# A change to a kernel

A Trainium2 kernel in Tile. Each change is traced through the code before it is run; then its result is given, and at the end why.

## The inputs

From the reference program:

~~~python
D_MODEL = 1024
BATCH = 1
SEQ = 2048
DEPTH = 1
CHUNK = 64
QBLOCK = 128
HEAD_DIM = 64
MIX_WIDTH = D_MODEL
A_HEADS = 4
A_WIDTH = A_HEADS * 2 * HEAD_DIM
B_HEADS = 8
B_WIDTH = B_HEADS * HEAD_DIM
IN_WIDTH = 6 * 512
D_FF = ((8 * D_MODEL // 3 + 255) // 256) * 256
PLE_DIM = 256
ROPE_THETA = 10000.0
LN_EPS = 1e-5
DEEPNORM_ALPHA = (2.0 * DEPTH) ** 0.25
DEEPNORM_BETA = (8.0 * DEPTH) ** -0.25
kernel_name = "hymba_diff_stickbreak_deepnorm_encoder"
_first_inputs = setup_inputs
_narrow_inputs = setup_inputs
~~~

The reference program's inputs, by name, type and shape:

~~~text
x: float32 [1, 2048, 1024]
p: float32 [1, 1, 2048, 256]
ln_emb_g: float32 [1024]
ln_emb_b: float32 [1024]
w_in: float32 [1, 1024, 3072]
lam_q1: float32 [1, 64]
lam_k1: float32 [1, 64]
lam_q2: float32 [1, 64]
lam_k2: float32 [1, 64]
subln_g: float32 [1, 128]
w_out: float32 [1, 1024, 1024]
ln1_g: float32 [1, 1024]
ln1_b: float32 [1, 1024]
w_ffn_gate: float32 [1, 1024, 2816]
w_ffn_up: float32 [1, 1024, 2816]
w_ffn_down: float32 [1, 2816, 1024]
ln2_g: float32 [1, 1024]
ln2_b: float32 [1, 1024]
w_ple_gate: float32 [1, 1024, 1024]
b_ple_gate: float32 [1, 1024]
w_ple_proj: float32 [1, 256, 1024]
ln3_g: float32 [1, 1024]
ln3_b: float32 [1, 1024]
~~~

## The kernel

This version passes the check below.

~~~python
import math
from contextlib import ExitStack
import numpy as np
import concourse.bass as bass
import concourse.tile as tile
from concourse import mybir
from concourse.masks import make_identity
F32 = mybir.dt.float32
F32R = mybir.dt.float32r
BF16 = mybir.dt.bfloat16
AF = mybir.ActivationFunctionType
ALU = mybir.AluOpType
AX = mybir.AxisListType
PSUM = bass.MemoryType.PSUM
DRAM = bass.MemoryType.DRAM
S = 2048
D = 1024
KT = D // 128
FF = 2816
NF = FF // 128
PLE = 256
TG = 512
NTG = S // TG
EPS = 1e-5
ALPHA = 2.0 ** 0.25
NEG = -1e30
LAM_INIT = 0.8 - 0.6 * math.exp(-0.3 * 0)
RS = 2.0 ** -11
def trunk(tc, ctx, a, out):
    nc = tc.nc
    vec, act, pe, pool, sync = nc.vector, nc.scalar, nc.tensor, nc.gpsimd, nc.sync
    def f(t):
        return t.bitcast(F32)
    const = ctx.enter_context(tc.tile_pool(name="const", bufs=1))
    dram = ctx.enter_context(tc.tile_pool(name="scratch", bufs=1, space=DRAM))
    h0_d = dram.tile([S, D], F32, name="h0_d")
    qA_d = dram.tile([8, 2, 64, S], F32, name="qA_d")
    kA_d = dram.tile([8, 2, 64, S], F32, name="kA_d")
    qB_d = dram.tile([8, 2, 64, S], F32, name="qB_d")
    kB_d = dram.tile([8, 2, 64, S], F32, name="kB_d")
    vA_d = dram.tile([S, 4, 2, 128], F32, name="vA_d")
    vB_d = dram.tile([S, 8, 2, 64], F32, name="vB_d")
    mix_d = dram.tile([KT, 128, S], F32, name="mix_d")
    hT_d = dram.tile([NTG, KT, 128, 2, TG], F32, name="hT_d")
    ident = const.tile([128, 128], F32, name="ident")
    make_identity(nc, ident)
    identb = const.tile([128, 128], BF16, name="identb")
    vec.tensor_copy(identb, ident)
    maskA = const.tile([128, 64], BF16, name="maskA")
    pool.memset(maskA, 0.0)
    pool.memset(maskA[0:64], NEG)
    maskB = const.tile([128, 128], BF16, name="maskB")
    pool.memset(maskB, 0.0)
    pool.affine_select(out=maskB, in_=maskB, pattern=[[-1, 128]], base=-1, channel_multiplier=1,
                       compare_op=ALU.is_ge, fill=NEG)
    mhalf = const.tile([128, 4], F32, name="mhalf")
    pool.memset(mhalf, -0.5)
    epst = const.tile([128, 1], F32, name="epst")
    pool.memset(epst, EPS)
    ones = const.tile([128, 128], F32, name="ones")
    pool.memset(ones, 1.0)
    neglam = const.tile([128, 1], F32, name="neglam")
    gs2 = const.tile([128, 1], F32, name="gs2")
    with tc.tile_pool(name="lamp", bufs=1) as lp:
        lam = lp.tile([128, 4, 64], F32, name="lam")
        for j, n in enumerate(("lam_q1", "lam_k1", "lam_q2", "lam_k2")):
            sync.dma_start(out=lam[:, j], in_=a[n].to_broadcast([128, 64]))
        pr = lp.tile([128, 2, 64], F32, name="pr")
        vec.tensor_tensor(out=pr, in0=lam[:, 0:4:2], in1=lam[:, 1:4:2], op=ALU.mult)
        sm = lp.tile([128, 2], F32, name="sm")
        vec.tensor_reduce(out=sm, in_=pr, axis=AX.X, op=ALU.add)
        ee = lp.tile([128, 2], F32, name="ee")
        act.activation(out=ee, in_=sm, func=AF.Exp)
        vec.tensor_tensor(out=neglam, in0=ee[:, 1:2], in1=ee[:, 0:1], op=ALU.subtract)
        vec.tensor_scalar(out=neglam, in0=neglam, scalar1=-LAM_INIT, scalar2=None, op0=ALU.add)
        gcol = lp.tile([128, 1], F32, name="gcol")
        sync.dma_start(out=gcol, in_=a["subln_g"])
        vec.tensor_scalar(out=gs2, in0=gcol, scalar1=(1.0 - LAM_INIT) * RS, scalar2=None, op0=ALU.mult)
    def mm3(ps, lh, ll, rh, rl, first, last):
        pe.matmul(ps, lh, rh, start=first, stop=False)
        pe.matmul(ps, lh, rl, start=False, stop=False)
        pe.matmul(ps, ll, rh, start=False, stop=last)
    def split(src, hi, lo, lo_eng=None, scale=None, early=0):
        if early:
            with tc.high_priority(early):
                return split(src, hi, lo, lo_eng, scale)
        if scale is None:
            act.activation(out=hi, in_=src, func=AF.Copy)
            (lo_eng or vec).tensor_tensor(out=lo, in0=src, in1=f(hi), op=ALU.subtract)
        else:
            act.activation(out=hi, in_=src, func=AF.Copy, scale=scale)
            (lo_eng or vec).scalar_tensor_tensor(out=lo, in0=src, scalar=scale, in1=f(hi),
                                                 op0=ALU.mult, op1=ALU.subtract)
    def load_gb(gp, *names):
        res = []
        for name in names:
            hs = []
            for i in range(2):
                t = gp.tile([128, 512], F32, name="gb", tag="gb")
                sync.dma_start(out=t, in_=a[name][:, 512 * i:512 * i + 512].to_broadcast([128, 512]))
                hs.append(t)
            res.append(hs)
        return res
    def layer_norm(sp, src, dst, g, b):
        st = sp.tile([128, 2, 6], F32, name="st", tag="st")
        for j in range(2):
            vec.bn_stats(out=st[:, j], in_=src[:, 512 * j:512 * j + 512])
        mv = sp.tile([128, 2], F32, name="mv", tag="mv")
        vec.bn_aggr(out=mv, in_=st)
        rstd = sp.tile([128, 2], F32, name="rstd", tag="rstd")
        pool.tensor_tensor(out=rstd[:, 1:2], in0=mv[:, 1:2], in1=epst, op=ALU.add)
        pool.tensor_tensor(out=rstd[:, 0:1], in0=rstd[:, 1:2], in1=mhalf[:, 0:1], op=ALU.pow)
        hs = [slice(0, 512), slice(512, 1024)]
        for j in range(2):
            vec.scalar_tensor_tensor(out=src[:, hs[j]], in0=src[:, hs[j]], scalar=mv[:, 0:1], in1=g[j],
                                     op0=ALU.subtract, op1=ALU.mult)
        for j in range(2):
            vec.scalar_tensor_tensor(out=dst[:, hs[j]], in0=src[:, hs[j]], scalar=rstd[:, 0:1], in1=b[j],
                                     op0=ALU.mult, op1=ALU.add)
    def to_T(tp, tag, hp, src_tiles, res):
        for k in range(KT):
            ps = tp.tile([128, TG], F32, name="ps", tag=tag)
            for j in range(4):
                pe.transpose(ps[:, 128 * j:128 * j + 128], src_tiles[j][:, 128 * k:128 * k + 128], ident)
            t = hp.tile([128, 2, TG], F32R, name="hT", tag="hT")
            split(ps, t[:, 0], t[:, 1])
            res.append(t)
            yield 0.44
    def load_w(wp, src, tag="w", bufs=None):
        n = src.shape[-1]
        raw = wp.tile([128, n], F32, name="raw", tag="raw", bufs=3)
        sync.dma_start(out=raw, in_=src)
        w = wp.tile([128, 2, n], F32R, name="w", tag=tag, bufs=bufs)
        split(raw, w[:, 0], w[:, 1], lo_eng=pool)
        return w
    def drain(g):
        for _ in g:
            pass
    def merge(*streams):
        drain(merged(*streams))
    def merged(*streams):
        st = [[x[0], float(x[1]), 0.0, x[2] if len(x) > 2 else 0.0] for x in streams]
        while st:
            s = min(st, key=lambda s: s[3] + (1 - s[3]) * s[2] / s[1])
            try:
                cost = next(s[0])
                s[2] += cost
                yield cost
            except StopIteration:
                st.remove(s)
    def advance(g, cost):
        for c in g:
            cost -= c
            if cost <= 0:
                break
    def w_cols(wp, w0, n, tag="w"):
        return [load_w(wp, a["w_in"][128 * k:128 * k + 128, w0:w0 + n], tag) for k in range(KT)]
    def project(c, hT, tg, wp, op, pp, js=None, ws=None):
        c0 = tg * TG
        if c in (0, 1):
            cs = op.tile([128, 2, TG], F32, name="cs", tag="cs", bufs=1)
            sync.dma_start(out=cs[:, 0], in_=a["cos"][:, c0:c0 + TG])
            sync.dma_start(out=cs[:, 1], in_=a["sin"][:, c0:c0 + TG])
            dst = qA_d if c == 0 else kA_d
            for j in js:
                ws = ws or w_cols(wp, 512 * c + 256 * j, 256)
                ps = []
                for hf in range(2):
                    p_ = pp.tile([128, TG], F32, name="pj", tag="pj")
                    m0 = 128 * hf
                    for k in range(KT):
                        mm3(p_, ws[k][:, 0, m0:m0 + 128], ws[k][:, 1, m0:m0 + 128],
                            hT[k][:, 0], hT[k][:, 1], k == 0, k == KT - 1)
                        yield 0.65
                    ps.append(p_)
                t = [op.tile([128, 2, TG], F32, name=f"rt{i}", tag="hl") for i in range(2)]
                for i in range(2):
                    vec.tensor_tensor(out=t[i][:, 0], in0=ps[i], in1=cs[:, i], op=ALU.mult)
                    vec.tensor_tensor(out=t[1 - i][:, 1], in0=ps[i], in1=cs[:, 1 - i], op=ALU.mult)
                pool.tensor_tensor(out=t[0][:, 0], in0=t[0][:, 0], in1=t[1][:, 0], op=ALU.subtract)
                pool.tensor_tensor(out=t[0][:, 1], in0=t[0][:, 1], in1=t[1][:, 1], op=ALU.add)
                for hf in range(2):
                    hl = op.tile([128, 2, TG], F32R, name="hl", tag="hl")
                    split(t[0][:, hf], hl[:, 0], hl[:, 1], scale=0.125 if c == 0 else None)
                    for s in range(2):
                        sync.dma_start(out=dst[4 * j:4 * j + 4, s, 32 * hf:32 * hf + 32, c0:c0 + TG],
                                       in_=f(hl[:, s]))
            return
        ws = ws or w_cols(wp, 512 * c, 512)
        if c in (3, 4):
            dst = qB_d if c == 3 else kB_d
            for m in range(4):
                p_ = pp.tile([128, TG], F32, name="pj", tag="pj")
                for k in range(KT):
                    mm3(p_, ws[k][:, 0, 128 * m:128 * m + 128], ws[k][:, 1, 128 * m:128 * m + 128],
                        hT[k][:, 0], hT[k][:, 1], k == 0, k == KT - 1)
                    yield 0.65
                hl = op.tile([128, 2, TG], F32R, name="hl", tag="hl")
                split(p_, hl[:, 0], hl[:, 1], scale=0.125 if c == 3 else None)
                for s in range(2):
                    sync.dma_start(out=dst[2 * m:2 * m + 2, s, :, c0:c0 + TG], in_=f(hl[:, s]))
        else:
            nh, hd = (4, 128) if c == 2 else (8, 64)
            dst = vA_d if c == 2 else vB_d
            for j in range(4):
                p_ = pp.tile([128, 512], F32, name="pj", tag="pj")
                t0 = 128 * j
                for k in range(KT):
                    mm3(p_, hT[k][:, 0, t0:t0 + 128], hT[k][:, 1, t0:t0 + 128],
                        ws[k][:, 0], ws[k][:, 1], k == 0, k == KT - 1)
                    yield 0.65
                hl = op.tile([128, nh, 2, hd], F32R, name="hl", tag="hl")
                split(p_.rearrange("p (h e) -> p h e", h=nh), hl[:, :, 0], hl[:, :, 1])
                sync.dma_start(out=dst[c0 + t0:c0 + t0 + 128], in_=f(hl))
    def stage_embed():
        with ExitStack() as es:
            pl = lambda n, bufs, **kw: es.enter_context(tc.tile_pool(name=n, bufs=bufs, reuse_waits="tile", **kw))
            hp, xp, sp, gp = pl("p_h", 16), pl("p_x", 2), pl("p_s", 4), pl("p_g", 4)
            wp, op = pl("p_w1", 8), pl("p_o1", 6)
            tp, pp = pl("p_tp", 2, space=PSUM), pl("p_pp", 6, space=PSUM)
            gb = []
            def embed(tg):
                tiles = []
                for j in range(4):
                    r0 = tg * TG + j * 128
                    ht = xp.tile([128, D], F32, name="ht", tag="ht", bufs=6)
                    sync.dma_start(out=ht, in_=a["x"][r0:r0 + 128])
                    if not gb:
                        gb.extend(load_gb(gp, "ln_emb_g", "ln_emb_b"))
                    layer_norm(sp, ht, ht, *gb)
                    sync.dma_start(out=h0_d[r0:r0 + 128], in_=ht)
                    tiles.append(ht)
                return tiles
            wres = {}
            def chunks(tg, hT, cs):
                for c in cs:
                    if c not in wres:
                        wres[c] = w_cols(wp, 512 * c, 512 if c == 2 else 256, f"w{c}")
                    yield from project(c, hT, tg, wp, op, pp, (0,), wres[c])
            def turn(tg, tiles, hT):
                yield from to_T(tp, "tp", hp, tiles, hT)
                for k in range(KT):
                    sync.dma_start(out=hT_d[tg, k], in_=f(hT[k]))
            hT = []
            drain(turn(0, embed(0), hT))
            for tg in range(NTG):
                if tg + 1 < NTG:
                    tiles = embed(tg + 1)
                drain(chunks(tg, hT, (0, 1)))
                nxt = []
                if tg + 1 < NTG:
                    merge((chunks(tg, hT, (2,)), 20.8), (turn(tg + 1, tiles, nxt), 3.5))
                else:
                    drain(chunks(tg, hT, (2,)))
                hT = nxt
    QG = 256
    HP = 200
    def heads_a(need, kp, ep, wp, sp, op, sc, tp, vp):
        pend = tail = nt = None
        for h in range(4):
            yield from need(h)
            kts = [[None] * 4 for _ in range(2)]
            vts = [None] * 4
            for qg in range(S // QG):
                box = []
                cs = 4 * (qg * 2 + 1.5) * 128 * 2 / 2400 + 0.2
                gens = [(scores_a(h, qg, kts, vts, box, kp, ep, sp, sc), cs)]
                if pend is not None:
                    gens.append(pend)
                if tail is not None:
                    gens.append((tail_a(*tail, sp, op, tp), 1.0, 0.1))
                yield from merged(*gens)
                tail = nt
                nt = []
                pend = (sums_a(h, qg, box, nt, wp, op, tp, vp), (qg + 1) * 1.07, 0.25)
        yield from pend[0]
        yield from tail_a(*tail, sp, op, tp)
        yield from tail_a(*nt, sp, op, tp)
    def scores_a(h, qg, kts, vts, box, kp, ep, sp, sc):
        q0 = qg * QG
        kb = q0 // 512
        if q0 % 512 == 0:
            for m in range(2):
                kt = kp.tile([128, 512], F32R, name="kt", tag="kt", bufs=8)
                sync.dma_start(out=f(kt), in_=kA_d[2 * h + m, :, :, 512 * kb:512 * kb + 512]
                               .rearrange("s d t -> (s d) t"))
                kts[m][kb] = kt
            vt = kp.tile([128, 4, 2, 128], F32R, name="vt", tag="vt", bufs=5)
            sync.dma_start(out=f(vt), in_=vA_d[512 * kb:512 * kb + 512, h]
                           .rearrange("(t p) s e -> p t s e", p=128))
            vts[kb] = vt
        qts = []
        for m in range(2):
            qt = kp.tile([128, 2, QG], F32R, name="qt", tag="qt", bufs=4)
            for r in range(2):
                sync.dma_start(out=f(qt[64 * r:64 * r + 64]),
                               in_=qA_d[2 * h + m, :, :, q0:q0 + QG].rearrange("s d t -> d s t"))
            qts.append(qt)
        ws = []
        l0s = sp.tile([128, 2], F32, name="l0s", tag="l0s")
        for t in range(2):
            nk = q0 + 128 * (t + 1)
            es_, ls = [], []
            for m in range(2):
                e = ep.tile([128, S], F32, name=f"e{m}", tag=f"e{m}", bufs=4 if m == 0 else 2)
                parts = [(k0, min(512, nk - k0)) for k0 in range(0, nk, 512)]
                np_ = len(parts)
                mx = sp.tile([128, 4], F32, name="mx", tag="mx")
                for i, (k0, w) in enumerate(parts):
                    ps = sc.tile([128, 512], F32, name="ps", tag="sc")
                    diag = i == np_ - 1
                    ks = kts[m][i][:, :w]
                    pe.matmul(ps[:, :w], qts[m][:, 0, 128 * t:128 * t + 128], ks, start=True, stop=False)
                    pe.matmul(ps[:, :w], qts[m][:, 1, 128 * t:128 * t + 128], ks, start=False, stop=not diag)
                    if diag:
                        pe.matmul(ps[:, w - 64:w], identb, maskA, start=False, stop=True)
                    vec.tensor_scalar(out=e[:, k0:k0 + w], in0=ps[:, :w], scalar1=-1.0,
                                      scalar2=mx[:, i - 1:i] if i else 3.0e38, op0=ALU.mult, op1=ALU.min,
                                      accum_out=mx[:, i:i + 1])
                    yield w * 2 / 2400
                l = sp.tile([128, 3], F32, name="l", tag="l")
                es2 = list(range(0, nk, 1024))
                for i, k0 in enumerate(es2):
                    ks = slice(k0, min(nk, k0 + 1024))
                    act.activation(out=e[:, ks], in_=e[:, ks], func=AF.Exp, scale=-1.0,
                                   bias=mx[:, np_ - 1:np_], accum_out=l[:, i:i + 1])
                if len(es2) > 1:
                    vec.tensor_tensor(out=l[:, 2:3], in0=l[:, 0:1], in1=l[:, 1:2], op=ALU.add)
                    l = l[:, 2:3]
                else:
                    l = l[:, 0:1]
                es_.append(e)
                ls.append(l)
            r = sp.tile([128, 1], F32, name="r", tag="r")
            vec.reciprocal(out=r, in_=ls[1])
            vec.scalar_tensor_tensor(out=r, in0=ls[0], scalar=neglam, in1=r,
                                     op0=ALU.mult, op1=ALU.mult)
            vec.tensor_scalar(out=l0s[:, t:t + 1], in0=ls[0], scalar1=RS, scalar2=None, op0=ALU.mult)
            for k0 in range(0, nk, 1024):
                ks = slice(k0, min(nk, k0 + 1024))
                vec.scalar_tensor_tensor(out=es_[0][:, ks], in0=es_[1][:, ks], scalar=r,
                                          in1=es_[0][:, ks], op0=ALU.mult, op1=ALU.add)
            ws.append(es_[0])
        box.extend((ws, l0s, list(vts)))
    def sums_a(h, qg, box, tail, wp, op, tp, vp):
        q0 = qg * QG
        ws, l0s, vts = box
        av = vp.tile([128, QG], F32, name="av", tag="av")
        last = q0 // 128 + 1
        def turned(i):
            ps = tp.tile([128, 2, QG], F32, name="pt", tag="tp")
            wt = wp.tile([128, 2, 2, QG], F32R, name="wt", tag="wt")
            for u in range(2):
                for j in range(2):
                    if i + u <= q0 // 128 + j:
                        pe.transpose(ps[:, u, 128 * j:128 * j + 128],
                                     ws[j][:, 128 * (i + u):128 * (i + u) + 128], ident)
            if i + 1 < last:
                split(ps, wt[:, 0], wt[:, 1], early=HP)
            else:
                split(ps[:, 0], wt[:, 0, 0], wt[:, 1, 0], early=HP)
                split(ps[:, 1, 128:], wt[:, 0, 1, 128:], wt[:, 1, 1, 128:], early=HP)
            return wt
        wt = turned(0)
        yield 0.45
        for i in range(0, last + 1, 2):
            nx = turned(i + 2) if i + 2 <= last else None
            for u in range(2):
                c0 = 128 if i + u == last else 0
                v = vts[(i + u) // 4]
                mm3(av[:, c0:], v[:, (i + u) % 4, 0], v[:, (i + u) % 4, 1],
                    wt[:, 0, u, c0:], wt[:, 1, u, c0:], i + u == 0, i + u == last)
            wt = nx
            yield 1.07 if i + 2 <= last else 0.64
        y = op.tile([128, QG], F32, name="y", tag="y", bufs=2)
        act.activation(out=y, in_=av, func=AF.Copy)
        sq = op.tile([128, QG], F32, name="sq", tag="sq")
        act.activation(out=sq, in_=av, func=AF.Square, scale=RS)
        tail.extend((h, q0, y, sq, l0s))
    def tail_a(h, q0, y, sq, l0s, sp, op, tp):
        ss = tp.tile([128, 2], F32, name="ss", tag="tp")
        for t in range(2):
            pe.matmul(ss[:, t:t + 1], sq[:, 128 * t:128 * t + 128], ones[:, 0:1], start=True, stop=True)
        le = sp.tile([128, 2], F32, name="le", tag="le")
        vec.scalar_tensor_tensor(out=le, in0=l0s, scalar=EPS, in1=l0s, op0=ALU.mult, op1=ALU.mult)
        den = sp.tile([128, 2], F32, name="den", tag="den")
        vec.scalar_tensor_tensor(out=den, in0=ss, scalar=1.0 / 128.0, in1=le, op0=ALU.mult, op1=ALU.add)
        rst = sp.tile([128, 2], F32, name="rst", tag="rst")
        pool.tensor_tensor(out=rst, in0=den, in1=mhalf[:, 0:2], op=ALU.pow)
        dg = op.tile([128, QG], F32, name="dg", tag="dg")
        for t in range(2):
            vec.tensor_scalar(out=dg[:, 128 * t:128 * t + 128], in0=ident, scalar1=rst[:, t:t + 1],
                              scalar2=None, op0=ALU.mult)
        yield 0.5
        rb = tp.tile([128, QG], F32, name="rb", tag="tp")
        pe.matmul(rb, ones, dg, start=True, stop=True)
        mo = op.tile([128, QG], F32, name="mo", tag="mo")
        vec.scalar_tensor_tensor(out=mo, in0=y, scalar=gs2, in1=rb, op0=ALU.mult, op1=ALU.mult)
        sync.dma_start(out=mix_d[h, :, q0:q0 + QG], in_=mo)
        yield 0.4
    rot = [0]
    def group_b(tg, ep, oms, sp, kp, wp, op, sc, tp, vp):
        q0 = tg * TG
        blocks = [(h, c, sub) for h in range(8) for c in range(tg, -1, -1) for sub in range(2)]
        st = {}
        def scores(blk, u):
            h, c, sub = blk
            if sub == 0 and u == 0:
                if c == tg:
                    qt = kp.tile([128, 2, TG], F32R, name="qt", tag="qt", bufs=2)
                    for r in range(2):
                        sync.dma_start(out=f(qt[64 * r:64 * r + 64]),
                                       in_=qB_d[h, :, :, q0:q0 + TG].rearrange("s d t -> d s t"))
                    cy = sp.tile([128, 4], F32, name="cy", tag="cy") if tg else None
                    st["q"] = qt, cy
                kt = kp.tile([128, 512], F32R, name="kt", tag="kt", bufs=2)
                sync.dma_start(out=f(kt), in_=kB_d[h, :, :, 512 * c:512 * c + 512].rearrange("s d t -> (s d) t"))
                vt = kp.tile([128, 4, 2, 64], F32R, name="vt", tag="vt", bufs=3)
                sync.dma_start(out=f(vt), in_=vB_d[512 * c:512 * c + 512, h].rearrange("(t p) s e -> p t s e", p=128))
                st["k"] = kt, vt
            qt, cy = st["q"]
            kt, vt = st["k"]
            if u == 0:
                st[blk] = [], vt
            t = 2 * sub + u
            diag = c == tg
            w = 128 * (t + 1) if diag else 512
            ps = sc.tile([128, 512], F32, name="ps", tag="sc")
            pe.matmul(ps[:, :w], qt[:, 0, 128 * t:128 * t + 128], kt[:, :w], start=True, stop=False)
            pe.matmul(ps[:, :w], qt[:, 1, 128 * t:128 * t + 128], kt[:, :w], start=False, stop=not diag)
            if diag:
                pe.matmul(ps[:, w - 128:w], identb, maskB, start=False, stop=True)
            om = oms[rot[0] % len(oms)]
            rot[0] += 1
            be = ep.tile([128, 512], F32, name="be", tag="be", bufs=6)
            pr = ep.tile([128, 513], F32, name="pr", tag="pr", bufs=2)
            act.activation(out=om[:, 512 - w:512], in_=ps[:, :w], func=AF.Sigmoid, scale=-1.0)
            act.activation(out=be[:, :w], in_=ps[:, :w], func=AF.Sigmoid)
            rev = om[:, 512:511 - w if w < 512 else None:-1]
            vec.tensor_tensor_scan(out=pr[:, w::-1], data0=rev, data1=rev,
                                   initial=1.0 if diag else cy[:, t:t + 1], op0=ALU.mult, op1=ALU.bypass)
            if c:
                vec.tensor_copy(out=cy[:, t:t + 1], in_=pr[:, 0:1])
            pool.tensor_tensor(out=be[:, :w], in0=be[:, :w], in1=pr[:, 1:w + 1], op=ALU.mult)
            st[blk][0].append(be)
            return w * 2 / 2400
        def turned(blk, p):
            h, c, sub = blk
            ws, vt = st[blk]
            pt = tp.tile([128, 2, 256], F32, name="pt", tag="tp")
            wt = wp.tile([128, 2, 2, 256], F32R, name="wt", tag="wt")
            cut = c == tg and p == sub
            for u in range(2):
                for j in range(u if cut else 0, 2):
                    i = 2 * p + u
                    pe.transpose(pt[:, u, 128 * j:128 * j + 128], ws[j][:, 128 * i:128 * i + 128], ident)
            if cut:
                split(pt[:, 0], wt[:, 0, 0], wt[:, 1, 0])
                split(pt[:, 1, 128:], wt[:, 0, 1, 128:], wt[:, 1, 1, 128:])
            else:
                split(pt, wt[:, 0], wt[:, 1])
            return wt, cut
        def sums(blk, p, wt, cut):
            h, c, sub = blk
            vt = st[blk][1]
            if c == tg and sub == 0 and p == 0:
                st["av"] = vp.tile([128, TG], F32, name="av", tag="av")
            av = st["av"]
            for u in range(2):
                i = 2 * p + u
                c0 = 128 if cut and u else 0
                o = av[:, 256 * sub + c0:256 * sub + 256]
                vs = vt[:, i].rearrange("p s e -> p (s e)")
                pe.matmul(o, vs, wt[:, 0, u, c0:], start=c == tg and sub == 0 and i == 0, stop=False)
                pe.matmul(o, vs, wt[:, 1, u, c0:], start=False, stop=c == 0 and sub == 1 and i == pairs(blk) * 2 - 1)
        def pairs(blk):
            return blk[2] + 1 if blk[1] == tg else 2
        def finish(h):
            av = st["av"]
            y = op.tile([64, TG], F32, name="yb", tag="y")
            act.activation(out=y, in_=av[64:128], func=AF.Copy)
            mo = op.tile([64, TG], F32, name="mob", tag="mo")
            vec.tensor_tensor(out=mo, in0=av[0:64], in1=y, op=ALU.add)
            r0 = 64 * (h % 2)
            sync.dma_start(out=mix_d[4 + h // 2, r0:r0 + 64, q0:q0 + TG], in_=mo)
        steps = [(blk, p) for blk in blocks for p in range(pairs(blk))]
        after = dict(zip(blocks, blocks[1:]))
        yield scores(blocks[0], 0)
        yield scores(blocks[0], 1)
        yield scores(blocks[1], 0)
        wt = turned(*steps[0])
        yield 0.44
        for n, (blk, p) in enumerate(steps):
            first, last = p == 0, p == pairs(blk) - 1
            nb = after.get(blk)
            if first and nb:
                yield scores(nb, 1)
            if last and nb and nb in after:
                yield scores(after[nb], 0)
            nx = turned(*steps[n + 1]) if n + 1 < len(steps) else None
            sums(blk, p, *wt)
            wt = nx
            yield 0.87
            if last and blk[1] == 0 and blk[2] == 1:
                finish(blk[0])
    def cost_b(tg):
        n = 8 * (tg * 4 * 512 + 1280)
        return n * 2 / 2400 + 8 * (tg * 4 + 3) * 0.87
    def dense(b_of):
        with ExitStack() as es:
            pl = lambda n, bufs, **kw: es.enter_context(tc.tile_pool(name=n, bufs=bufs, reuse_waits="tile", **kw))
            fp, w1, gp, sp, op = pl("d_f", 4), pl("d_w1", 4), pl("d_g", 4), pl("d_s", 4), pl("d_o", 2)
            tk, wp, hp = pl("d_t", 8), pl("d_w2", 5), pl("d_h", 12)
            gu, acc = pl("d_gu", 2, space=PSUM), pl("d_acc", 2, space=PSUM)
            def mixT(tg):
                res = []
                for k in range(KT):
                    raw = wp.tile([128, TG], F32, name="mraw", tag="raw", bufs=3)
                    sync.dma_start(out=raw, in_=mix_d[k, :, tg * TG:tg * TG + TG])
                    t = hp.tile([128, 2, TG], F32R, name="mT", tag="hT")
                    split(raw, t[:, 0], t[:, 1])
                    res.append(t)
                return res
            def part(lhs, ws, j):
                ps = acc.tile([128, 512], F32, name="acc", tag="acc")
                n = len(ws)
                for i in range(n):
                    l = lhs[i]
                    mm3(ps, l[:, 0, 128 * j:128 * j + 128], l[:, 1, 128 * j:128 * j + 128],
                        ws[i][:, 0], ws[i][:, 1], i == 0, i == n - 1)
                    yield 0.65
                return ps
            def w_tiles(name, ks, fh):
                return [load_w(wp, a[name][128 * k:128 * k + 128, 512 * fh:512 * fh + 512]) for k in ks]
            def add_to(s, ps, first):
                if first:
                    vec.scalar_tensor_tensor(out=s, in0=s, scalar=ALPHA, in1=ps, op0=ALU.mult, op1=ALU.add)
                else:
                    vec.tensor_tensor(out=s, in0=s, in1=ps, op=ALU.add)
            def out_proj(tg, ht, mT):
                load_h0(tg, ht)
                for p in range(2):
                    yield from out_part(p, ht, mT)
                drain(norm(ht, "ln1"))
            def load_h0(tg, ht):
                for j in range(4):
                    t = tk.tile([128, D], F32, name="tok", tag="tok")
                    r0 = tg * TG + 128 * j
                    sync.dma_start(out=t, in_=h0_d[r0:r0 + 128])
                    ht.append(t)
            def out_both(ht, mT):
                for p in range(2):
                    yield from out_part(p, ht, mT)
            def out_part(p, ht, mT):
                ks = range(4 * p, 4 * p + 4)
                for fh in range(2):
                    ws = w_tiles("w_out", ks, fh)
                    for j in range(4):
                        ps = yield from part([mT[k] for k in ks], ws, j)
                        add_to(ht[j][:, 512 * fh:512 * fh + 512], ps, p == 0)
            def norm(ht, name):
                g, b = load_gb(gp, name + "_g", name + "_b")
                for j in range(4):
                    layer_norm(sp, ht[j], ht[j], g, b)
                    yield 1.0
            def normed_T(ht, name, hT):
                yield from norm(ht, name)
                yield 2.0
                yield from to_T(acc, "acc", hp, ht, hT)
            def gate_up(m, hT):
                pss = []
                for name in ("w_ffn_gate", "w_ffn_up"):
                    ps = gu.tile([128, TG], F32, name="gu", tag="gu")
                    for kh in range(2):
                        raw = w1.tile([128, 4, 128], F32, name="w1r", tag="w1r", bufs=2)
                        sync.dma_start(out=raw, in_=a[name][m, :, 4 * kh:4 * kh + 4])
                        w = w1.tile([128, 2, 4, 128], F32R, name="w1", tag="w1")
                        split(raw, w[:, 0], w[:, 1], lo_eng=pool)
                        for k in range(4):
                            kk = 4 * kh + k
                            mm3(ps, w[:, 0, k], w[:, 1, k], hT[kk][:, 0], hT[kk][:, 1], kk == 0, kk == KT - 1)
                            yield 0.65
                    pss.append(ps)
                sg = op.tile([128, TG], F32, name="sg", tag="sg")
                act.activation(out=sg, in_=pss[0], func=AF.Sigmoid)
                vec.tensor_tensor(out=sg, in0=sg, in1=pss[0], op=ALU.mult)
                vec.tensor_tensor(out=sg, in0=sg, in1=pss[1], op=ALU.mult)
                ft = fp.tile([128, 2, TG], F32R, name="ft", tag="ft")
                split(sg, ft[:, 0], ft[:, 1])
                return ft
            PF = 3
            parts = [list(range(m, min(m + PF, NF))) for m in range(0, NF, PF)]
            def ffn(h1, hT, fts, p0, p1):
                for p, ms in list(enumerate(parts))[p0:p1]:
                    for m in ms + [ms[-1] + 1]:
                        if m < NF and m not in fts:
                            fts[m] = yield from gate_up(m, hT)
                    for fh in range(2):
                        ws = w_tiles("w_ffn_down", ms, fh)
                        for j in range(4):
                            ps = yield from part([fts[m] for m in ms], ws, j)
                            add_to(h1[j][:, 512 * fh:512 * fh + 512], ps, p == 0)
            def embedded(tg, use):
                pT = []
                for k in range(2):
                    raw = wp.tile([128, TG], F32, name="praw", tag="raw", bufs=3)
                    sync.dma_start(out=raw, in_=a["pT"][128 * k:128 * k + 128, tg * TG:tg * TG + TG])
                    t = hp.tile([128, 2, TG], F32R, name="pT", tag="hT")
                    split(raw, t[:, 0], t[:, 1])
                    pT.append(t)
                for fh in range(2):
                    ws = w_tiles("w_ple_proj", range(2), fh)
                    for j in range(4):
                        ps = yield from part(pT, ws, j)
                        use(j, slice(512 * fh, 512 * fh + 512), ps)
            def ple(tg, h2, hT, es_=None):
                bg, = load_gb(gp, "b_ple_gate")
                gts = [fp.tile([128, D], F32, name="gt", tag="ft") for _ in range(4)]
                def gated(j, fs, e):
                    vec.tensor_tensor(out=gts[j][:, fs], in0=gts[j][:, fs], in1=e, op=ALU.mult)
                    add_to(h2[j][:, fs], gts[j][:, fs], True)
                for p in range(2):
                    ks = range(4 * p, 4 * p + 4)
                    for fh in range(2):
                        fs = slice(512 * fh, 512 * fh + 512)
                        ws = w_tiles("w_ple_gate", ks, fh)
                        for j in range(4):
                            ps = yield from part([hT[k] for k in ks], ws, j)
                            vec.tensor_tensor(out=gts[j][:, fs], in0=gts[j][:, fs] if p else bg[fh], in1=ps,
                                              op=ALU.add)
                            if p:
                                act.activation(out=gts[j][:, fs], in_=gts[j][:, fs], func=AF.Sigmoid)
                                if es_:
                                    gated(j, fs, es_[j][:, fs])
                if not es_:
                    yield from embedded(tg, gated)
                drain(norm(h2, "ln3"))
                for j in range(4):
                    r0 = tg * TG + 128 * j
                    sync.dma_start(out=out[r0:r0 + 128], in_=h2[j])
            h1, hT = [], []
            drain(out_proj(0, h1, mixT(0)))
            drain(to_T(acc, "acc", hp, h1, hT))
            for tg in range(1, NTG):
                drain(b_of(tg))
            for tg in range(NTG):
                more = tg + 1 < NTG
                drain(ffn(h1, hT, {}, 0, len(parts)))
                h2, h1, h2T, hT = h1, [], [], []
                if more:
                    mT = mixT(tg + 1)
                    load_h0(tg + 1, h1)
                    merge((out_both(h1, mT), 41.6), (normed_T(h2, "ln2", h2T), 9.5))
                    merge((ple(tg, h2, h2T), 52.0), (normed_T(h1, "ln1", hT), 9.5))
                else:
                    es_ = [tk.tile([128, D], F32, name="e", tag="tok") for _ in range(4)]
                    def keep(j, fs, ps):
                        act.activation(out=es_[j][:, fs], in_=ps, func=AF.Copy)
                    drain(norm(h2, "ln2"))
                    drain(embedded(tg, keep))
                    drain(to_T(acc, "acc", hp, h2, h2T))
                    drain(ple(tg, h2, h2T, es_))
    with ExitStack() as pes:
        stage_embed()
        wp = pes.enter_context(tc.tile_pool(name="p_w", bufs=9, reuse_waits="tile"))
        op = pes.enter_context(tc.tile_pool(name="p_o", bufs=5, reuse_waits="tile"))
        hp = pes.enter_context(tc.tile_pool(name="q_h", bufs=8, reuse_waits="tile"))
        def filler(tg, cs, pp):
            hT = []
            for k in range(KT):
                t = hp.tile([128, 2, TG], F32R, name="hTq", tag="hT")
                sync.dma_start(out=f(t), in_=hT_d[tg, k])
                hT.append(t)
            for c in cs:
                yield from project(c, hT, tg, wp, op, pp, (1,))
        with ExitStack() as es:
            pl = lambda n, bufs, **kw: es.enter_context(tc.tile_pool(name=n, bufs=bufs, reuse_waits="tile", **kw))
            kp, ep, ap_, sp, aop = pl("a_k", 2), pl("a_e", 1), pl("a_w", 2), pl("a_s", 6), pl("a_o", 1)
            pp = pl("a_pp", 2, space=PSUM)
            sc, tp, vp = pl("a_sc", 3, space=PSUM), pl("a_tp", 2, space=PSUM), pl("a_vp", 1, space=PSUM)
            left = [0]
            def fill():
                for tg in range(4):
                    yield from filler(tg, (0, 1), pp)
                left[0] = 1
                for tg in range(3):
                    yield from filler(tg, (3, 4, 5), pp)
            fg = fill()
            def need(h):
                if h == 2:
                    while not left[0]:
                        yield next(fg)
            with tc.manual_schedule(engines={mybir.EngineType.PE}):
                merge((heads_a(need, kp, ep, ap_, sp, aop, sc, tp, vp), 8 * 17408 * 2 / 2400 + 4 * 36 * 1.07 + 32),
                      (fg, 83.2 + 3 * 62.4))
        bes = ExitStack()
        pl = lambda n, bufs, **kw: bes.enter_context(
            tc.tile_pool(name=n, bufs=bufs, reuse_waits="tile", side="right", **kw))
        kp, ep, ap_, sp, aop, cp = pl("b_k", 2), pl("b_e", 1), pl("b_w", 2), pl("b_s", 3), pl("b_o", 1), pl("b_c", 1)
        oms = []
        for i in range(2):
            om = cp.tile([128, 513], F32, name=f"om{i}")
            pool.memset(om[:, 512:513], 1.0)
            oms.append(om)
        def b_of(tg):
            return group_b(tg, ep, oms, sp, kp, ap_, aop, sc, tp, vp)
        with ExitStack() as es:
            pl0 = lambda n, bufs: es.enter_context(tc.tile_pool(name=n, bufs=bufs, space=PSUM, reuse_waits="tile"))
            sc, tp, vp, pp = pl0("b0_sc", 3), pl0("b0_tp", 2), pl0("b0_vp", 1), pl0("b_pp", 2)
            drain(b_of(0))
            drain(filler(3, (3, 4, 5), pp))
        sc, tp, vp = pl("b_sc", 2, space=PSUM), pl("b_tp", 1, space=PSUM), pl("b_vp", 1, space=PSUM)
    dense(b_of)
    bes.close()
_ORDER = ["x", "pT", "ln_emb_g", "ln_emb_b", "w_in", "cos", "sin", "lam_q1", "lam_k1", "lam_q2", "lam_k2",
          "subln_g", "w_out", "ln1_g", "ln1_b", "w_ffn_gate", "w_ffn_up", "w_ffn_down", "ln2_g", "ln2_b",
          "w_ple_gate", "b_ple_gate", "w_ple_proj", "ln3_g", "ln3_b"]
def layout(inputs):
    i = {k: np.asarray(v) for k, v in inputs.items()}
    o = {"x": i["x"][0], "pT": i["p"][0, 0].T}
    for n in ("ln_emb_g", "ln_emb_b"):
        o[n] = i[n].reshape(1, D)
    for n in ("lam_q1", "lam_k1", "lam_q2", "lam_k2", "ln1_g", "ln1_b", "ln2_g", "ln2_b", "b_ple_gate",
              "ln3_g", "ln3_b"):
        o[n] = i[n]
    o["subln_g"] = i["subln_g"].reshape(128, 1)
    w = i["w_in"][0]
    parts = []
    for c in range(6):
        p = w[:, 512 * c:512 * c + 512]
        if c < 2:
            p = p.reshape(D, 2, 4, 2, 32).transpose(0, 1, 3, 2, 4).reshape(D, 512)
        parts.append(p)
    o["w_in"] = np.concatenate(parts, axis=1)
    inv = (np.float32(1) / (10000.0 ** (np.arange(0, 64, 2) / 64)).astype(np.float32)).astype(np.float32)
    ang = inv[:, None] * np.arange(S, dtype=np.float32)[None, :]
    o["cos"] = np.tile(np.cos(ang), (4, 1))
    o["sin"] = np.tile(np.sin(ang), (4, 1))
    for n in ("w_out", "w_ffn_down", "w_ple_gate", "w_ple_proj"):
        o[n] = i[n][0]
    for n in ("w_ffn_gate", "w_ffn_up"):
        o[n] = i[n][0].reshape(KT, 128, NF, 128).transpose(2, 1, 0, 3)
    return {k: np.ascontiguousarray(o[k]) for k in _ORDER}
def kernel(**inputs):
    import concourse.bacc as bacc
    from concourse.bass_utils import run_bass_kernel_spmd
    nc = bacc.Bacc("TRN2", target_bir_lowering=False, num_devices=1)
    lay = layout(inputs)
    arrays, aps = {}, {}
    for name, v in lay.items():
        arrays[f"in_{name}_dram"] = v
        aps[name] = nc.dram_tensor(f"in_{name}_dram", v.shape, mybir.dt.from_np(v.dtype), kind="ExternalInput").ap()
    out = nc.dram_tensor("out_0_dram", (S, D), F32, kind="ExternalOutput").ap()
    with tile.TileContext(nc, schedule_with_timeline_sim=True) as tc, ExitStack() as ctx:
        trunk(tc, ctx, aps, out)
    r = run_bass_kernel_spmd(nc, [arrays], core_ids=[0])
    return r.results[0]["out_0_dram"].reshape(1, S, D)
~~~

## The check

Each version is built for the chip and then run in the instruction-level simulator with its race detector on. The run must end, and the outputs must be finite and agree with the reference within bounds. A version can fail by a data race, a semaphore race, a deadlock, NaN or inf, wrong values, a read of memory that it has not written, or a refusal by the build. The simulator fills memory that was never written with NaN and refuses most reads of bytes that still belong to an earlier tile. Tile gives a tile its slot at its first write; tiles of one tag take their slots in the order in which the code first writes them, while other ready work may be reordered; a deadlock over slots is found when the kernel is built. The race detector takes semaphore waits and drains, with what follows from them, as order. Queue order serves between TensorE's matmuls and transposes, except in the row-tile case below; on another engine it does not order a compute instruction's write after an earlier compute instruction's read, whatever the distance. It also counts as data races, when nothing orders them, two engines on one PSUM bank and 32-partition quadrant, reads included; two matmuls from different row tiles of one tiling mode into one bank and quadrant; and two Pool instructions in which different Q7 cores both read or both write the same 16 partitions, the cores being counted from each operand's start partition. A wait on an engine's compute instruction covers its earlier compute instructions. Most reads of SBUF or PSUM bytes last written under another tensor's name are refused, padding included.

## Change 1, to the kernel above

~~~diff
--- before.py
+++ after.py
@@ -268,13 +268,12 @@
                 if pend is not None:
                     gens.append(pend)
                 if tail is not None:
-                    gens.append((tail_a(*tail, sp, op, tp), 1.0, 0.1))
+                    gens.append((tail_a(*tail, sp, op, tp), 1.0, 0.05))
                 yield from merged(*gens)
                 tail = nt
                 nt = []
                 pend = (sums_a(h, qg, box, nt, wp, op, tp, vp), (qg + 1) * 1.07, 0.25)
-        yield from pend[0]
-        yield from tail_a(*tail, sp, op, tp)
+        yield from merged(pend, (tail_a(*tail, sp, op, tp), 1.0, 0.05))
         yield from tail_a(*nt, sp, op, tp)
     def scores_a(h, qg, kts, vts, box, kp, ep, sp, sc):
         q0 = qg * QG
@@ -349,7 +348,7 @@
         last = q0 // 128 + 1
         def turned(i):
             ps = tp.tile([128, 2, QG], F32, name="pt", tag="tp")
-            wt = wp.tile([128, 2, 2, QG], F32R, name="wt", tag="wt")
+            wt = wp.tile([128, 2, 2, QG], F32R, name="wt", tag="wt", bufs=3)
             for u in range(2):
                 for j in range(2):
                     if i + u <= q0 // 128 + j:
@@ -361,42 +360,45 @@
                 split(ps[:, 0], wt[:, 0, 0], wt[:, 1, 0], early=HP)
                 split(ps[:, 1, 128:], wt[:, 0, 1, 128:], wt[:, 1, 1, 128:], early=HP)
             return wt
-        wt = turned(0)
-        yield 0.45
+        wts = [turned(0)]
+        yield 0.43
+        if last > 1:
+            wts.append(turned(2))
+            yield 0.43
         for i in range(0, last + 1, 2):
-            nx = turned(i + 2) if i + 2 <= last else None
+            if i + 4 <= last:
+                wts.append(turned(i + 4))
+            wt = wts.pop(0)
             for u in range(2):
                 c0 = 128 if i + u == last else 0
                 v = vts[(i + u) // 4]
                 mm3(av[:, c0:], v[:, (i + u) % 4, 0], v[:, (i + u) % 4, 1],
                     wt[:, 0, u, c0:], wt[:, 1, u, c0:], i + u == 0, i + u == last)
-            wt = nx
-            yield 1.07 if i + 2 <= last else 0.64
+            yield 1.07 if i + 4 <= last else 0.64
         y = op.tile([128, QG], F32, name="y", tag="y", bufs=2)
         act.activation(out=y, in_=av, func=AF.Copy)
-        sq = op.tile([128, QG], F32, name="sq", tag="sq")
+        sq = op.tile([128, QG], F32, name="sq", tag="sq", bufs=1)
         act.activation(out=sq, in_=av, func=AF.Square, scale=RS)
         tail.extend((h, q0, y, sq, l0s))
     def tail_a(h, q0, y, sq, l0s, sp, op, tp):
         ss = tp.tile([128, 2], F32, name="ss", tag="tp")
         for t in range(2):
             pe.matmul(ss[:, t:t + 1], sq[:, 128 * t:128 * t + 128], ones[:, 0:1], start=True, stop=True)
-        le = sp.tile([128, 2], F32, name="le", tag="le")
+        le = sp.tile([128, 2], F32, name="le", tag="le", bufs=2)
         vec.scalar_tensor_tensor(out=le, in0=l0s, scalar=EPS, in1=l0s, op0=ALU.mult, op1=ALU.mult)
-        den = sp.tile([128, 2], F32, name="den", tag="den")
+        den = sp.tile([128, 2], F32, name="den", tag="den", bufs=2)
         vec.scalar_tensor_tensor(out=den, in0=ss, scalar=1.0 / 128.0, in1=le, op0=ALU.mult, op1=ALU.add)
-        rst = sp.tile([128, 2], F32, name="rst", tag="rst")
+        rst = sp.tile([128, 2], F32, name="rst", tag="rst", bufs=2)
         pool.tensor_tensor(out=rst, in0=den, in1=mhalf[:, 0:2], op=ALU.pow)
-        dg = op.tile([128, QG], F32, name="dg", tag="dg")
+        dg = op.tile([128, QG], F32, name="dg", tag="sq", bufs=1)
         for t in range(2):
             vec.tensor_scalar(out=dg[:, 128 * t:128 * t + 128], in0=ident, scalar1=rst[:, t:t + 1],
                               scalar2=None, op0=ALU.mult)
         yield 0.5
         rb = tp.tile([128, QG], F32, name="rb", tag="tp")
         pe.matmul(rb, ones, dg, start=True, stop=True)
-        mo = op.tile([128, QG], F32, name="mo", tag="mo")
-        vec.scalar_tensor_tensor(out=mo, in0=y, scalar=gs2, in1=rb, op0=ALU.mult, op1=ALU.mult)
-        sync.dma_start(out=mix_d[h, :, q0:q0 + QG], in_=mo)
+        vec.scalar_tensor_tensor(out=y, in0=y, scalar=gs2, in1=rb, op0=ALU.mult, op1=ALU.mult)
+        sync.dma_start(out=mix_d[h, :, q0:q0 + QG], in_=y)
         yield 0.4
     rot = [0]
     def group_b(tg, ep, oms, sp, kp, wp, op, sc, tp, vp):
@@ -675,7 +677,9 @@
                 yield from project(c, hT, tg, wp, op, pp, (1,))
         with ExitStack() as es:
             pl = lambda n, bufs, **kw: es.enter_context(tc.tile_pool(name=n, bufs=bufs, reuse_waits="tile", **kw))
-            kp, ep, ap_, sp, aop = pl("a_k", 2), pl("a_e", 1), pl("a_w", 2), pl("a_s", 6), pl("a_o", 1)
+            kp, ep, sp = pl("a_k", 2), pl("a_e", 1), pl("a_s", 6)
+            ap_ = sp
+            aop = sp
             pp = pl("a_pp", 2, space=PSUM)
             sc, tp, vp = pl("a_sc", 3, space=PSUM), pl("a_tp", 2, space=PSUM), pl("a_vp", 1, space=PSUM)
             left = [0]
@@ -690,7 +694,7 @@
                 if h == 2:
                     while not left[0]:
                         yield next(fg)
-            with tc.manual_schedule(engines={mybir.EngineType.PE}):
+            if 1:
                 merge((heads_a(need, kp, ep, ap_, sp, aop, sc, tp, vp), 8 * 17408 * 2 / 2400 + 4 * 36 * 1.07 + 32),
                       (fg, 83.2 + 3 * 62.4))
         bes = ExitStack()
~~~

### Trace

1. The hunks in order.
- `heads_a`: the start offset of `tail_a` goes from 0.1 to 0.05. The last `pend` and `tail_a(*tail)` are now merged.
- `turned`: tag `wt` gets `bufs=3`.
- `sums_a`: transposes are prefetched two pairs ahead through the list `wts`, with new costs. `sq` gets `bufs=1`.
- `tail_a`: `le`, `den`, `rst` get `bufs=2`. `dg` moves to tag `sq` with `bufs=1`. `mo` is removed, `y` is scaled in place and stored.
- Pools: `a_w` and `a_o` are removed, and `ap_` and `aop` alias `sp` (`a_s`, bufs 6).
- `tc.manual_schedule` for PE is replaced by `if 1:`.

2. Tags in the shared pool. `a_s` now holds `l0s`, `mx`, `l`, `r` (6 slots), `le`, `den`, `rst` (2), `wt` (3), `y` (2) and `sq` (1). No unintended name clash arises. `sq` and `dg` are both `[128, QG]` F32, 1 KiB per partition.

3. SBUF change, per partition. A `wt` tile is 2·2·256·4 = 4096 B, so the third slot adds 4096 B. The `dg` and `mo` slots go, freeing 2048 B. `le`, `den`, `rst` lose 4 small slots each. Growth is about 2 KiB or less. The peak depends on padding and placement that are not printed, so no total is formed. The author's trimming suggests a tight budget, and this remains a risk.

4. Does `wts` index correctly? `last = 2*qg + 1`.
- qg=0: last=1, `wts=[t0]`, i=0 pops t0.
- qg=1: last=3, `[t0,t2]`; i=0: 4≤3 is false, pops t0; i=2 pops t2.
- qg=2: last=5; i=0 appends t4, pops t0; then t2, t4.
- qg=7: last=15; appends t4..t14 for i=0..10; pops t0..t14 over 8 trips.
Every pop matches its `i`. The cut branch in `turned` (`i + 1 < last` false) still falls on i=last−1, and `c0 = 128` reads only the written `128:` part.

5. Slots of `wt`. At trip i, t(i+4) is written while t(i) and t(i+2) are live: three tiles, `bufs=3`. t(i+4) takes the slot of t(i−2), whose `mm3` reads came a trip earlier. The next group's t0 follows all reads of this group, since `merged` drains each `pend`. Three slots suffice.

6. Slots of PSUM tag `tp` (2). `pt` is freed by `split` inside the same `turned` call. `ss` is read by `den` before the first yield, and `rb` is read by the scaling before the second. No tile of this tag lives across a yield, so no cycle forms there.

7. The single slot of tag `sq`. Number the groups n. In iteration n: `pend` = sums(n−1); `nt` on entry is the list that sums(n−1) fills; `tail` is the list of sums(n−2). So sums(n−1) writes sq(n−1) at its end, in the same `merged` as tail(n−2), which reads sq(n−2), writes dg(n−2), and reads dg(n−2) in `pe.matmul(rb, ones, dg, ...)`. The needed code order is: ss matmuls on sq(n−2), dg write, rb matmul, then sq(n−1). If sq(n−1) were traced between dg's write and the rb matmul, Tile could still delay it until the release, provided PE is free to run rb. If sq(n−1) came before dg(n−2), the slot would pass sq(n−2), sq(n−1), dg(n−2); dg would wait for tail(n−1) one iteration later, while y(n) and others queue behind. The order has to be run.

8. Keys in `merged`: off + (1−off)·spent/total. Tail: key 0.05 at first; after its first step 0.05 + 0.95·0.5 = 0.525; after the second, 0.905. Sums starts at 0.25, so the first tail step (ss, dg write) always precedes any sums step. dg(n−2) is therefore written before sq(n−1).

9. When is sq(n−1) traced? On the `next` after the final yield of sums.
- Sums of qg=0, total 1.07: key 0.25, then 0.25 + 0.75·0.43/1.07 = 0.551, then 1.0. Tail's 0.525 is below both, so rb is traced first.
- qg=1, total 2.14: costs 0.43, 0.43, 0.64, 0.64, sum 2.14; final key 1.0.
- qg=7, total 8.56: 0.86 + 6·1.07 + 2·0.64 = 8.56; final key 1.0.
The sq write happens at key about 1.0, after the tail's step at 0.525 and its end at 0.905. The order of the slot is sq(n−2), dg(n−2), sq(n−1), each released before the next is traced.

10. Can dg take the slot of the sq it follows? sq's only readers are the two ss matmuls. dg depends on `rst`, from `den`, from `ss`, so it is downstream of those reads anyway. The `l0s`/`ident` inputs are unrelated to the slot. Both halves of dg are written (t=0,1) under its own name before rb reads the whole tile.

11. The ending. After the last iteration N=31: `tail` holds the list of sums(30), filled in that iteration; `pend` = sums(31), filling `nt`. `merged(pend, tail_a(*tail))` uses the same keys, so tail(30) finishes before sq(31). `*nt` is unpacked after the drain. At the start: n=0 has no tail, n=1 has `tail = None` from the initial `nt`, and n=2 unpacks a filled list.

12. `y` in place. y(n−2) is read and written by one `scalar_tensor_tensor` with identical ranges and one PSUM input, `rb`; then the DMA reads it. y(n−1) is written later in the same iteration into the second slot. y(n) reuses y(n−2)'s slot one iteration later, after the release that covers the DMA. F32 to F32 on `sync` is a plain copy. The arithmetic equals the former `mo`.

13. `le`, `den`, `rst` with 2 slots: one tile per tail, each consumed within the first step of that tail. `l0s` lives three iterations against 6 slots. `e0` (4 slots): scores(n) writes two while sums(n−1) reads two, and the transposes now come earlier, which frees them sooner.

14. Removal of `manual_schedule`. PE work may now be reordered, but dependencies remain tracked by tile. `need(h)` still traces the filler's writes to `qA_d`/`kA_d` for heads 2 and 3 before their loads. Accumulation groups are ordered by writes to the same PSUM tile, and `av`, `pj`, `sc`, `tp` tiles lie in separate banks. Since every slot is released, in code order, before its next tile is traced (steps 5, 6, 9, 12), the traced order is a feasible schedule, and first writes per tag follow it, so no slot cycle appears from the printed lines.

15. Weighing. No fault is certain. The riskiest new access is dg and sq sharing one slot; it is closed by the 0.05 offset and cost keys, which put `pe.matmul(rb, ones, dg, ...)` before `act.activation(out=sq, ...)`. The remaining possibilities are an SBUF refusal from the third `wt` slot and a build deadlock from free PE ordering. The version is expected to pass.

Verdict before the run: it passes the check (chance of passing: 72 in 100).

### Result

The version passed the check.

## Why change 1 passed

A near version deadlocked:

~~~text
DeadlockException: Deadlock detected!
Tile dg_9685 (needed by I-9686, InstTensorScalarPtr from kernel.py::396) is waiting for a slot of tag 'sq' of pool 'a_s' (bufs=1); all of that tag's slots are held by sq_9674.
Tile w_10682 (needed by I-10683, InstActivation from kernel.py::88) is waiting for a slot of tag 'w' (without tag= or offset=, a tile's tag is its name) of pool 'p_w' (bufs=9); all of that tag's slots are held by w_10517, w_10522, w_10527, w_10532, w_10537, w_10542, w_10547, w_10552, w_10677.
[cut]
~~~

From that version to this one:

~~~diff
--- before.py
+++ after.py
@@ -274,6 +274,5 @@
                 nt = []
                 pend = (sums_a(h, qg, box, nt, wp, op, tp, vp), (qg + 1) * 1.07, 0.25)
-        yield from pend[0]
-        yield from tail_a(*tail, sp, op, tp)
+        yield from merged(pend, (tail_a(*tail, sp, op, tp), 1.0, 0.05))
         yield from tail_a(*nt, sp, op, tp)
     def scores_a(h, qg, kts, vts, box, kp, ep, sp, sc):
~~~

The easiest place to break is the single slot of tag `sq`, which now serves both `sq` and `dg` (`tag="sq", bufs=1`). The rule comes from the check: tiles of one tag are first written in code order, so with a single slot each must be releasable before the next is written.

The near version ends `heads_a` with `yield from pend[0]`, then `tail_a(*tail, ...)`. The last `sums_a` writes its `sq` first, and the previous group's `dg` comes after it. That last `sq` is read only by the `ss` matmuls of `tail_a(*nt, ...)`. These wait on work that needs `dg`: in tag `tp`, `rb` is first written before that `ss`, and the `rb` matmul reads `dg`. The message matches: `dg_9685` waits for the slot held by `sq_9674`, an earlier-numbered tile. The wait of `w_10682` is likely a consequence. No program was built.

`yield from merged(pend, (tail_a(*tail, sp, op, tp), 1.0, 0.05))` restores the order. The tail's keys 0.05 and 0.525 place `dg` and `pe.matmul(rb, ones, dg, ...)` before the final `act.activation(out=sq, ...)`, which comes at key 1.0. The original kernel used the unmerged ending safely because `dg` had its own tag. The pass is a simulator result; the chip was not run.

The trace in hindsight. Steps 7, 9 and 11 decided it: they found the shared slot, ran the keys, and showed the merged ending keeps tail(30) before the last `sq`. Step 7 foresaw the order the near version deadlocked on.

Recounted, the three live `wt` tiles of step 5, the costs 1.07, 2.14, 8.56 and the keys 0.551, 0.525, 0.905 all stand.

Step 3 formed no space total. The pass settles both doubts of step 15: SBUF fits, and free PE ordering builds without deadlock.

To carry over. When two tiles of a software-pipelined loop are put on one tag with `bufs=1`, trace their write order in the drain code after the loop as well as in the steady state. The next group's tile must not be first written in code before the previous group's second tile if its own readers wait on work that needs that second tile.
